# A change to a kernel

A Trainium2 kernel in raw Bass for eight cores. Each change is traced through the code before it is run; then its result is given, and at the end why.

## The inputs

From the reference program:

~~~python
D_MODEL = 2048
BATCH = 4
SEQ = 2048
DEPTH = 2
DEC_BATCH = 128
DEC_SEQ = 1
D_MIX_A = D_MODEL // 2
A_HEADS = 8
A_HEAD_DIM = D_MIX_A // A_HEADS
CHUNK = 128
D_MIX_B = D_MODEL // 2
POOL_WINDOWS = (2, 4, 8, 16)
POOL_GROUPS = 4
POOL_GROUP_DIM = D_MIX_B // POOL_GROUPS
POOL_BUF = 15
D_MIX_C = D_MODEL // 2
CONV_WIDTH = 31
CONV_BUF = CONV_WIDTH - 1
N_BRANCH = 3
N_IN = 2 * D_MIX_A + D_MIX_B + 2 * D_MIX_C + N_BRANCH * D_MODEL
D_FF = ((8 * D_MODEL // 3 + 255) // 256) * 256
LN_EPS = 1e-5
def setup_inputs(seed: int = 0) -> dict:
    key = jax.random.key(seed)
    ks = jax.random.split(key, 26)
    beta = (8.0 * DEPTH) ** -0.25
    def nrm(k, shape, scale):
        return jax.random.normal(k, shape, jnp.float32) * scale
    def gain(k, shape):
        return 1.0 + nrm(k, shape, 0.02)
    L = DEPTH
    return {
        "x_prompt": nrm(ks[0], (BATCH, SEQ, D_MODEL), 1.0),
        "x_sample": nrm(ks[1], (DEC_BATCH, DEC_SEQ, D_MODEL), 1.0),
        "state_pool": nrm(ks[2], (L, DEC_BATCH, POOL_BUF, D_MIX_B), 1.0),
        "state_conv": nrm(ks[3], (L, DEC_BATCH, CONV_BUF, D_MIX_C), 1.0),
        "w_in": nrm(ks[4], (L, D_MODEL, N_IN), D_MODEL ** -0.5),
        "b_in": nrm(ks[5], (L, N_IN), 0.02),
        "a_ln_g": gain(ks[6], (L, D_MIX_A)),
        "a_ln_b": nrm(ks[7], (L, D_MIX_A), 0.02),
        "a_ws": nrm(ks[8], (L, A_HEADS, CHUNK, CHUNK), 0.5 * CHUNK ** -0.5),
        "a_bs": 1.0 + nrm(ks[9], (L, A_HEADS, CHUNK), 0.1),
        "w_a_out": nrm(ks[10], (L, D_MIX_A, D_MODEL), beta * D_MIX_A ** -0.5),
        "b_w_group": nrm(ks[11], (L, POOL_GROUPS, POOL_GROUP_DIM, POOL_GROUP_DIM), POOL_GROUP_DIM ** -0.5),
        "b_scale": 1.0 + nrm(ks[12], (L, D_MIX_B), 0.1),
        "w_b_out": nrm(ks[13], (L, D_MIX_B, D_MODEL), beta * D_MIX_B ** -0.5),
        "c_w_dw": nrm(ks[14], (L, CONV_WIDTH, D_MIX_C), CONV_WIDTH ** -0.5),
        "c_b_dw": nrm(ks[15], (L, D_MIX_C), 0.02),
        "c_ln_g": gain(ks[16], (L, D_MIX_C)),
        "c_ln_b": nrm(ks[17], (L, D_MIX_C), 0.02),
        "w_c_out": nrm(ks[18], (L, D_MIX_C, D_MODEL), beta * D_MIX_C ** -0.5),
        "w_out": nrm(ks[19], (L, D_MODEL, D_MODEL), beta * D_MODEL ** -0.5),
        "ln1_g": gain(ks[20], (L, D_MODEL)),
        "ln1_b": nrm(ks[21], (L, D_MODEL), 0.02),
        "w_ffn_up": nrm(ks[22], (L, D_MODEL, 2 * D_FF), D_MODEL ** -0.5),
        "w_ffn_down": nrm(ks[23], (L, D_FF, D_MODEL), beta * D_FF ** -0.5),
        "ln2_g": gain(ks[24], (L, D_MODEL)),
        "ln2_b": nrm(ks[25], (L, D_MODEL), 0.02),
    }
~~~

## The kernel

This version passes the check below. Parts that the changes do not touch are left out, as marked.

~~~python
import numpy as np
from contextlib import ExitStack
import concourse.bass as bass
import concourse.mybir as mybir
from concourse.bass_utils import run_bass_kernel_spmd
F32 = mybir.dt.float32
BF16 = mybir.dt.bfloat16
AF = mybir.ActivationFunctionType
ALU = mybir.AluOpType
AX = mybir.AxisListType
D = 2048
NIN = 11264
# ... lines 13 to 28 left out
class Signal:
    def __init__(self, nc, stack, name, known):
        self.sem = stack.enter_context(nc.semaphore(name))
        self.name = name
        self.n = 0
        self.after = {}
        self.known = known
    def up(self, *key, by=1):
        self.n += by
        assert key not in self.after, (self.name, key)
        self.after[key] = self.n
        return by
    def at(self, *key):
        if self.known is None:
            return 1
        return self.known["sig", self.name][key]
# ... lines 45 to 48 left out
    def wait_ge(self, sig, value):
        if self.seen.get(sig.name, 0) < value:
            self.seen[sig.name] = value
            self.engine.wait_ge(sig.sem, value)
# ... lines 53 to 65 left out
        before = self.order[i - self.size] if i >= self.size else None
# ... lines 67 to 80 left out
        self.before = {}
# ... lines 82 to 86 left out
    def of(self, *key):
        return self.place[key]
    def give(self, sig, *key):
        assert key in self.place and key not in self.back, key
        self.back[key] = (sig, sig.n)
BB = (((0, 367), (367, 367), (734, 366)), ((0, 357), (357, 357), (714, 356)))
FB = (((0, 357), (357, 357), (714, 356)), ((0, 347), (347, 347), (694, 346)))
QB = (((0, 352), (352, 351), (703, 351)), ((30, 342), (372, 341), (713, 341)))
WIDTH = (1070, 1040)
X_PIECES = BB[0] + ((COL_F, 68),)
THIRDS = ((0, 16), (16, 16), (32, 12))
START_F = ((0, 0), (1, 0), (0, 1), (1, 1), (2, 0), (2, 1), (0, 2), (1, 2), (2, 2))
# ... lines 99 to 104 stand in the diff
    return [(8, COL_S, 16)] + ([(HALO_V, COL_H, 128)] if l == 0 else []) + [(t, t * 128, 128) for t in range(8)]
def panel_loads():
    for l in range(DEPTH):
        for key in (("c", 0), ("c", 1), ("b", 0), ("c", 2), ("c", 3), ("c", 4), ("b", 1), ("c", 5), ("b", 2), ("c", 6),
                    ("c", 7), ("b", 3)):
            yield (l,) + key
        yield from rest_of_layer(l)
def panel_releases():
    for l in range(DEPTH):
        for key in (("c", 0), ("c", 1), ("c", 2), ("b", 0), ("c", 3), ("b", 1), ("c", 4), ("c", 5), ("b", 2), ("c", 6),
                    ("c", 7), ("b", 3)):
            yield (l,) + key
# ... lines 117 to 147 left out
PACKED = packed_panels()
def emit(nc, known):
    def din(name, shape):
        return nc.dram_tensor(name, list(shape), F32, kind="ExternalInput").ap()
    def dout(name, shape):
        return nc.dram_tensor(name, list(shape), F32, kind="ExternalOutput").ap()
# ... lines 154 to 183 left out
    gkeep = [nc.dram_tensor(f"gkeep{i}", [128, 1088], BF16, kind="Internal").ap() for i in range(2)]
    xkeep = nc.dram_tensor("xkeep", [WIDTH[0], D], F32, kind="Internal").ap()
    with ExitStack() as st:
        def sb(name, shape, dt=F32):
            return st.enter_context(nc.sbuf_tensor(name, list(shape), dt))
# ... lines 189 to 205 left out
        stats = [sb(f"stats{i}", [128, 32]) for i in range(10)]
# ... lines 207 to 213 left out
        ps = [st.enter_context(nc.psum_tensor(f"ps{i}", [128, 512], F32)) for i in range(8)]
        psb = [p.bitcast(BF16) for p in ps]
# ... lines 216 to 228 left out
        glu = [part(xf_, i * 2176, [128, 1088], BF16) for i in range(2)]
# ... lines 230 to 232 left out
        shifted = part(xf_, A3, [128, 4, 1082], BF16)
# ... lines 234 to 249 left out
        vbf = part(xf_, A3, [128, 10, 1024], BF16)
# ... lines 251 to 268 left out
        def spread(ap, *dims):
            return bass.AP(ap.tensor, ap.offset, [list(ap.ap[0])] + [list(d) for d in dims])
# ... lines 271 to 282 left out
        xst = [signal(f"x{t}_stored") for t in range(9)]
# ... lines 284 to 288 left out
        full = signal("psum_full")
# ... lines 290 to 298 left out
        vb = signal("vbf_made")
# ... lines 300 to 306 left out
        glx = signal("glu_made")
        dg = signal("taps_made")
        wdl = signal("taps_loaded")
        gst = [signal(f"glu{i}_stored") for i in range(2)]
        shl = [signal(f"glu{i}_shifted") for i in range(2)]
        cv = signal("conv_made")
# ... lines 313 to 344 left out
        def _(pe):
# ... lines 346 to 365 left out
            def matmuls(Wv, K, o0, src, c0, n, *key):
                b = open_bank(*key)
                for k in range(K):
                    ins = pe.matmul(ps[b][:, 0:n], lhsT=Wv[:, k, o0:o0 + 128], rhs=src[:, k, c0:c0 + n],
                                    start=k == 0, stop=k == K - 1)
                ins.then_inc(full.sem, full.up(*key))
            def transposes(l, at, t):
                R = rows_of(0 if at == "in" else l, t)
# ... lines 374 to 397 left out
            def conv_pe(l, ch):
                W.wait_ge(dg, dg.at(l, ch))
                W.wait_ge(shl[ch % 2], shl[ch % 2].at(l, ch, 3))
                for i, (q0, n) in enumerate(QB[l]):
                    b = open_bank("cv", l, ch, i)
                    for m in range(8):
                        for g in range(4):
                            ins = pe.matmul(ps[b][32 * g:32 * g + 32, 0:n], lhsT=tapw[ch % 2][:, g * 8 + m, :],
                                            rhs=shifted[:, g, q0 + 4 * m:q0 + 4 * m + n],
                                            start=m == 0, stop=m == 7, tile_position=(0, 32 * g))
                    ins.then_inc(full.sem, full.up("cv", l, ch, i))
            def pool_mix(l, g):
                W.wait_ge(wgl, wgl.at(l, 3))
                W.wait_ge(pl, pl.at(l, 2 * g + 1))
                for dd in range(2):
                    for i, (c0, n) in enumerate(FB[l]):
                        matmuls(WG[:, 2 * g:2 * g + 2, :], 2, dd * 128, pooled, c0, n, "bm", l, 2 * g + dd, i)
            def branches_cb(l):
# ... lines 416 to 434 left out
                for ch in range(2, 8):
                    for i in range(3):
                        c_block(l, ch, i)
                    if ch % 2:
                        pool_mix(l, ch // 2 - 1)
                    if ch == 7:
                        conv_pe(l, 5)
                    for i in range(3):
                        b_block(l, ch - 1, i)
                    if ch < 7:
                        conv_pe(l, ch - 2)
                conv_pe(l, 6)
# ... lines 447 to 453 stand in the diff
                W.wait_ge(cas, cas.at(l, 7))
                for kind, src in (("sum", csum), ("sumsq", csq)):
                    b = open_bank(kind, l, j)
                    pe.matmul(ps[b][:, 0:n], lhsT=ones32[:, :], rhs=src[:, c0:c0 + n], start=True,
                              stop=True).then_inc(full.sem, full.up(kind, l, j))
            def v_tile(l, at, c0, R):
                for hh in range(2):
                    b = open_bank("v", l, at, hh)
                    pe.matmul(ps[b][0:R, 0:512], lhsT=sel[:, hh, 0:R], rhs=row[:, 0:512], start=True, stop=False)
                    for k in range(16):
                        need_panel(l, "v", hh, k // 8)
                        ins = pe.matmul(ps[b][0:R, 0:512], lhsT=xT[:, k, c0:c0 + R],
                                        rhs=panel(8, 512, l, "v", hh, k // 8)[:, k % 8, :], start=False, stop=k == 15)
                    ins.then_inc(full.sem, full.up("v", l, at, hh))
            def u_panel(l, p):
                need_panel(l, "u", p)
                for cc in range(2):
                    for i, (c0, n) in enumerate(FB[l]):
                        matmuls(panel(16, 256, l, "u", p), 16, cc * 128, xT, c0, n, "u", l, p * 2 + cc, i)
                slots.give(full, l, "u", p)
            def mix(l, h):
                for a in range(2):
                    b = open_bank("mix", l, h, a)
                    bias = spread(row[:, h % 4 * 128:h % 4 * 128 + 128], [0, 4], [1, 128])
                    pe.matmul(ps[b][:, 0:512].rearrange("p (a b) -> p a b", b=128), lhsT=sel[:, 2 + h // 4, :], rhs=bias,
# ... lines 479 to 485 stand in the diff
                W.wait_ge(vb, vb.at(l, 8))
                W.wait_ge(lnd, lnd.at(l, "v", 7))
                for hh in range(2):
                    b = open_bank("mix_s", l, hh)
                    pe.matmul(ps[b][:, 0:64].rearrange("p (a b) -> p a b", b=16), lhsT=sel[:, 2 + hh, :],
# ... lines 491 to 497 stand in the diff
                    b = open_bank("mix_h", l, hh)
                    pe.matmul(ps[b][:, 0:120].rearrange("p (a b) -> p a b", b=30), lhsT=sel[:, 2 + hh, :],
# ... lines 500 to 506 stand in the diff
                for half in range(2):
                    b = open_bank("rows", l, kind, half)
                    for c4 in range(4):
                        ins = pe.transpose(ps[b][0:n, c4 * 128:(c4 + 1) * 128], src[:, half * 4 + c4, :], ident[:, :])
                    ins.then_inc(full.sem, full.up("rows", l, kind, half))
            def branch_a(l):
                W.wait_ge(sell, sell.at("all"))
                W.wait_ge(mixw, mixw.at(l))
                need_xT(l, "in", 0, NTOK if l == 0 else WIDTH[0])
# ... lines 516 to 521 stand in the diff
                    for kh in range(2):
                        slots.give(full, l, "v", hh, kh)
                u_panel(l, 0)
                u_panel(l, 1)
                mix(l, 0)
                mix(l, 1)
                u_panel(l, 2)
                mix(l, 2)
                mix(l, 3)
                u_panel(l, 3)
                mix(l, 4)
                mix(l, 5)
                W.wait_ge(glx, glx.at(l, 7))
# ... lines 535 to 540 left out
            def merge(l):
                for dp in range(8):
                    for bi in BRANCHES:
                        src = (uT, bmix, cact)[bi]
                        for cc in range(2):
                            for i, (c0, n) in enumerate(FB[l]):
# ... lines 547 to 551 left out
                                elif bi == 1:
# ... lines 553 to 555 left out
                                matmuls(panel(8, 256, l, "br", dp, bi), 8, cc * 128, src, c0, n, "br", l, dp, bi, cc, i)
                        slots.give(full, l, "gate", dp, bi)
                        slots.give(full, l, "br", dp, bi)
            def out_tile(l, db, t):
                R = rows_of(l, t)
                b = open_bank("out", l, db, t)
                for k in range(16):
                    need_panel(l, "out", db, k // 8)
                    ins = pe.matmul(ps[b][0:R, 0:512], lhsT=merged[:, k, t * 128:t * 128 + R],
# ... lines 565 to 569 left out
            def down_tile(l, j, db, t):
                R = rows_of(l, t)
                f0, nf = THIRDS[j]
                b = open_bank("fd", l, j, db, t)
                for k in range(nf):
# ... lines 575 to 577 left out
                    ins = pe.matmul(ps[b][0:R, 0:512], lhsT=hT[:, k, t * 128:t * 128 + R],
# ... lines 579 to 636 left out
        def _(act):
            W = Waiter(act)
            def cast_x(l, at, t):
                order = (at, t) == ("mid", 0) or (at, t) == ("in", 0)
                R = rows_of(0 if at == "in" else l, t)
# ... lines 642 to 644 left out
                elif at == "mid":
# ... lines 646 to 649 left out
            def evict_xT(l, at, t):
                R = rows_of(0 if at == "in" else l, t)
                for half in range(2):
                    W.wait_ge(full, full.at("tr", l, at, t, half))
                    src = psb[banks.of("tr", l, at, t, half)][:, 0:1024].rearrange("p (k c) -> p k c", c=128)[:, :, 0:R]
                    act.copy(out=xT[:, half * 8:half * 8 + 8, t * 128:t * 128 + R],
                             in_=src).then_inc(xTs.sem, xTs.up(l, at, t, half))
                    banks.give(xTs, "tr", l, at, t, half)
            def std(l, at, t):
                R = rows_of(l, t) if at != "v" else 16 if t == 8 else 128
                W.wait_ge(st_, st_.at(l, at, t))
                act.activation(out=stats[t][0:R, 26:27], in_=stats[t][0:R, 25:26], func=AF.Sqrt, bias=epsT[0:R, 0:1],
                               scale=1.0).then_inc(sq_.sem, sq_.up(l, at, t))
            def sigmoid(func, bias, n, *key):
# ... lines 664 to 667 left out
                b = ps[banks.of(*key)][:, 0:n]
# ... lines 669 to 676 left out
            def hb_evict(l, ch, i):
# ... lines 678 to 683 left out
                elif l:
                    for t in (2, 3):
                        W.wait_ge(xst[t], xst[t].at(0))
                b = ps[banks.of("hb", l, ch, i)]
# ... lines 688 to 700 left out
                    ins.then_inc(hb.sem, hb.up(l, ch, i))
                banks.give(hb, "hb", l, ch, i)
            def conv_evict(l, ch):
                bias = PV(l, PV_CBD + ch)
                W.wait_ge(sts, sts.at(l))
                for i, (q0, n) in enumerate(QB[l]):
                    W.wait_ge(full, full.at("cv", l, ch, i))
                    b = ps[banks.of("cv", l, ch, i)]
                    m = 30 if q0 == 0 else 0
                    if m:
                        act.activation(out=conv[:, ch, COL_H:COL_E], in_=b[:, 0:30], func=AF.Identity, bias=bias, scale=1.0)
                    act.activation(out=conv[:, ch, q0 + m - 30:q0 + n - 30], in_=b[:, m:n], func=AF.Identity, bias=bias,
# ... lines 713 to 718 stand in the diff
                    for t in (4, 5, 6):
                        W.wait_ge(xst[t], xst[t].at(0))
                for dd in range(2):
                    ch = 2 * g + dd
                    for i, (c0, n) in enumerate(FB[l]):
                        W.wait_ge(full, full.at("bm", l, ch, i))
                        act.activation(out=bmix[:, ch, c0:c0 + n], in_=ps[banks.of("bm", l, ch, i)][:, 0:n], func=AF.Identity,
                                       scale=PV(l, PV_BSC + ch)).then_inc(bm.sem, bm.up(l, ch, i))
                        banks.give(bm, "bm", l, ch, i)
            def branches_cb(l):
                if l == 0:
                    for what, ch, i in START_C:
                        (c_gate if what == "c" else hb_evict)(l, ch, i)
                else:
# ... lines 733 to 739 left out
                    cast_x(l, "in", 5)
                    evict_xT(l, "in", 5)
                    c_gate(l, 0, 1)
                    cast_x(l, "in", 6)
                    c_gate(l, 1, 1)
                    evict_xT(l, "in", 6)
                    cast_x(l, "in", 7)
                    evict_xT(l, "in", 7)
                    hb_evict(l, 0, 0)
                    cast_x(l, "in", 8)
                    hb_evict(l, 0, 1)
                    evict_xT(l, "in", 8)
# ... lines 752 to 760 stand in the diff
                        conv_evict(l, 5)
                    for i in range(3):
# ... lines 763 to 773 stand in the diff
                    if n >= 2:
                        W.wait_ge(lnd, lnd.at(l, "v", v_tiles(l)[n - 2][0]))
                    if n == 2:
                        W.wait_ge(vb, vb.at(l, 8))
                        W.wait_ge(vstored, vstored.at(l))
                    act.activation(out=vraw[n % 2][0:R, hh * 512:hh * 512 + 512], in_=ps[banks.of("v", l, at, hh)][0:R, 0:512],
                                   func=AF.Gelu).then_inc(vr.sem, vr.up(l, at, hh))
                    banks.give(vr, "v", l, at, hh)
            def conv_square(l, ch):
                W.wait_ge(cv, cv.at(l, ch, 2))
                W.wait_ge(cvs, cvs.at(l, ch))
                if ch >= 2:
                    W.wait_ge(cas, cas.at(l, ch - 1))
                elif l:
                    for t in (7, 8):
                        W.wait_ge(xst[t], xst[t].at(0))
# ... lines 790 to 796 left out
            def conv_silu(l, j):
                c0, n = FB[l][j]
                W.wait_ge(pl, pl.at(l, 7))
                for ch in range(8):
                    W.wait_ge(cn, cn.at(l, j, ch))
                    act.activation(out=cact[:, ch, c0:c0 + n], in_=conv[:, ch, c0:c0 + n], func=AF.Silu, bias=PV(l, PV_CLB + ch),
                                   scale=PV(l, PV_CLG + ch)).then_inc(ca.sem, ca.up(l, j, ch))
            def gelu_u(l, p):
                for cc in range(2):
                    ch = p * 2 + cc
                    for i, (c0, n) in enumerate(FB[l]):
                        W.wait_ge(full, full.at("u", l, ch, i))
                        act.activation(out=uT[:, ch, c0:c0 + n], in_=ps[banks.of("u", l, ch, i)][:, 0:n], func=AF.Gelu,
                                       bias=PV(l, PV_BIN + ch), scale=1.0).then_inc(us.sem, us.up(l, ch, i))
                        banks.give(us, "u", l, ch, i)
            def copy_rows(l, n, i, kind):
                W.wait_ge(ca, ca.at(l, 2, 7))
                for half in range(2):
                    W.wait_ge(full, full.at("rows", l, kind, half))
                    act.copy(out=rowbuf[i][0:n, half * 512:half * 512 + 512],
                             in_=ps[banks.of("rows", l, kind, half)][0:n, 0:512]).then_inc(tev.sem, tev.up(l, kind, half))
                    banks.give(tev, "rows", l, kind, half)
            def branch_a(l):
# ... lines 820 to 836 stand in the diff
                W.wait_ge(cn, cn.at(l, 2, 7))
                for dp in range(8):
                    for bi in BRANCHES:
                        for cc in range(2):
                            for i, (c0, n) in enumerate(FB[l]):
                                sigmoid(AF.Sigmoid, PV(l, PV_BIN + 40 + bi * 16 + dp * 2 + cc), n, "gate", l, dp, bi, cc, i)
            def f_gate(l, f, i):
                sigmoid(AF.Silu, None, FB[l][i][1], "fg", l, f, i)
            def norm_start(l, kind, nl, at):
                std(l, kind, 0)
                std(l, kind, 1)
                cast_x(nl, at, 0)
# ... lines 849 to 898 left out
        def _(dve):
# ... lines 900 to 903 left out
            def ln_stats(l, at, t, R, pieces):
                s = stats[t]
# ... lines 906 to 908 left out
            def ln_mean(l, at, t, R, n):
                s = stats[t]
                dve.bn_aggr(out=s[0:R, 24:26], in_=s[0:R, 0:n * 6]).then_inc(st_.sem, st_.up(l, at, t))
            def ln_scale(l, at, t, R, src, g):
                s = stats[t]
                W.wait_ge(sq_, sq_.at(l, at, t))
                dve.reciprocal(out=s[0:R, 26:27], in_=s[0:R, 26:27]).then_inc(step.sem, step.up(step.n))
                stepped(dve.scalar_tensor_tensor(out=src, in0=src, scalar=s[0:R, 24:25], in1=g, op0=ALU.subtract, op1=ALU.mult))
            def ln_row(l, at, t):
                R = rows_of(l, t)
# ... lines 919 to 923 left out
                dve.scalar_tensor_tensor(out=xs, in0=xs, scalar=stats[t][0:R, 26:27], in1=slotf[slots.of(l, "ln", i + 1)][0:R, 0:D],
# ... lines 925 to 928 left out
            def evict_x(l, at, t, db, first, sig, *key):
                R = rows_of(l, t)
                W.wait_ge(full, full.at(*key))
                xs = x[0:R, t, db * 512:(db + 1) * 512]
                p = ps[banks.of(*key)][0:R, 0:512]
# ... lines 934 to 939 left out
            def x_stats(l, at, t, dbs, sig):
                R = rows_of(l, t)
# ... lines 942 to 958 left out
            def states(l):
# ... lines 960 to 962 left out
                if l:
                    for t in (3, 4):
                        W.wait_ge(xst[t], xst[t].at(0))
# ... lines 966 to 980 left out
            def glu_block(l, ch, i):
                c0, n = BB[l][i]
                g = gsig[(gs.at("cg", l, ch, i) - 1) % 3]
                G = glu[ch % 2]
# ... lines 985 to 987 left out
                if ch >= 2:
                    W.wait_ge(gst[ch % 2], gst[ch % 2].at(l, ch - 2))
                elif l:
                    W.wait_ge(xst[0], xst[0].at(0))
                p = ps[banks.of("cval", l, ch, i)]
# ... lines 993 to 1006 left out
                if i == 2:
                    lo = 0 if l == 0 else 30
                    W.wait_ge(gx, gx.n)
                    dve.tensor_scalar(out=G[:, lo:60], in0=G[:, lo:60], scalar1=mask[:, 0:1], scalar2=None,
                                      op0=ALU.mult).then_inc(glx.sem, glx.up(l, ch))
            def conv_sample(l, ch):
                W.wait_ge(sts, sts.at(l))
                W.wait_ge(glx, glx.at(l, ch))
                dve.scalar_tensor_tensor(out=conv[:, ch, COL_S:COL_H], in0=gtail[:, ch, 30:46], scalar=PV(l, PV_WDW + ch * 31 + 30),
                                         in1=convS[:, ch, :], op0=ALU.mult, op1=ALU.add).then_inc(cvs.sem, cvs.up(l, ch))
            def taps(l, ch):
                W.wait_ge(wdl, wdl.at(l))
                if ch >= 2:
                    W.wait_ge(full, full.at("cv", l, ch - 2, 2))
# ... lines 1021 to 1023 left out
            def pad_glu(l):
                if l:
                    W.wait_ge(xst[0], xst[0].at(0))
                for i in range(2):
                    ins = dve.memset(glu[i][:, 1084:1088], 0.0)
                stepped(ins)
            def pool_windows(l, ch):
                B = hbx[ch % 2]
                g = ch // 2
                w = POOL_W[g]
                lo = 0 if l == 0 else 30
                W.wait_ge(hb, hb.at(l, ch))
                if ch >= 2:
                    W.wait_ge(full, full.at("bm", l, 2 * g - 1, 2))
                elif l:
                    for t in (1, 2, 4):
                        W.wait_ge(xst[t], xst[t].at(0))
                stepped(dve.tensor_scalar(out=B[:, lo:45], in0=B[:, lo:45], scalar1=mask[:, 0:1], scalar2=None, op0=ALU.mult))
                cur = B
                off = lo
                for sh, dst in [(1, ptA), (2, ptB), (4, ptA), (8, ptB)][:g + 1]:
                    no = off + sh
                    stepped(dve.tensor_tensor(out=dst[:, no:1069], in0=cur[:, no:1069], in1=cur[:, off:1069 - sh], op=ALU.add))
                    cur = dst
                    off = no
                P = pooled[:, ch % 2, :]
                if l == 0:
                    dve.scalar_tensor_tensor(out=P[:, COL_H:COL_E], in0=cur[:, 15:45], scalar=1.0 / w, in1=B[:, 15:45],
                                             op0=ALU.mult, op1=ALU.subtract)
                dve.scalar_tensor_tensor(out=P[:, 16:NP], in0=cur[:, 61:1069], scalar=1.0 / w, in1=B[:, 61:1069],
                                         op0=ALU.mult, op1=ALU.subtract)
                stepped(dve.tensor_tensor(out=cur[:, 45:61], in0=cur[:, 45:61], in1=invc[:, g * 16:g * 16 + 16], op=ALU.mult))
                dve.tensor_tensor(out=P[:, 0:16], in0=cur[:, 45:61], in1=B[:, 45:61], op=ALU.subtract)
                W.wait_ge(sts, sts.at(l))
                hnew = hbtail[:, ch, 15:31]
                stepped(dve.tensor_tensor(out=poolS[:, ch, :], in0=poolS[:, ch, :], in1=hnew, op=ALU.add))
                dve.scalar_tensor_tensor(out=P[:, COL_S:COL_H], in0=poolS[:, ch, :], scalar=1.0 / w, in1=hnew, op0=ALU.mult,
                                         op1=ALU.subtract).then_inc(pl.sem, pl.up(l, ch))
                W.wait_ge(pl, pl.n)
            def branches_cb(l):
# ... lines 1064 to 1080 left out
                states(l)
                mix_weights(l)
                conv_sample(l, 0)
                conv_sample(l, 1)
                for ch in range(2, 8):
                    taps(l, ch - 2)
                    pool_windows(l, ch - 2)
                    for i in range(3):
                        glu_block(l, ch, i)
                    conv_sample(l, ch)
                    if ch >= 3:
                        conv_sums(l, ch - 3)
                taps(l, 6)
# ... lines 1094 to 1101 stand in the diff
                    W.wait_ge(vr, vr.at(l, at, hh))
                    ins = ln_stats(l, "v", at, R, [(hh, vraw[n % 2][0:R, hh * 512:hh * 512 + 512])])
                stepped(ins)
                ln_mean(l, "v", at, R, 2)
            def v_norm(l, n, at, R):
# ... lines 1107 to 1118 stand in the diff
                W.wait_ge(cas, cas.n)
                if ch == 1:
                    if l:
                        for t in (7, 8):
                            W.wait_ge(xst[t], xst[t].at(0))
                    dve.tensor_tensor(out=csum[:, 0:N], in0=conv[:, 0, 0:N], in1=conv[:, 1, 0:N], op=ALU.add)
                elif ch > 1:
                    dve.tensor_tensor(out=csum[:, 0:N], in0=csum[:, 0:N], in1=conv[:, ch, 0:N], op=ALU.add)
                if ch:
                    dve.tensor_tensor(out=csq[:, 0:N], in0=csq[:, 0:N], in1=sqbuf[:, 0:N],
                                      op=ALU.add).then_inc(cas.sem, cas.up(l, ch))
            def conv_mean(l, j):
                n = FB[l][j][1]
                mb, rb = meanb[j][:, 0:n], rstdb[j][:, 0:n]
                W.wait_ge(full, full.at("sum", l, j))
                stepped(dve.tensor_scalar(out=mb, in0=ps[banks.of("sum", l, j)][:, 0:n], scalar1=1.0 / 1024,
# ... lines 1135 to 1138 left out
                dve.scalar_tensor_tensor(out=rb, in0=ps[banks.of("sumsq", l, j)][:, 0:n], scalar=1.0 / 1024,
                                         in1=rb, op0=ALU.mult, op1=ALU.subtract).then_inc(var.sem, var.up(l, j))
                banks.give(var, "sumsq", l, j)
            def conv_norm(l, j):
                c0, n = FB[l][j]
                mb, rb = meanb[j][:, 0:n], rstdb[j][:, 0:n]
                for ch in range(8):
                    c = conv[:, ch, c0:c0 + n]
                    ins = dve.tensor_tensor(out=c, in0=c, in1=mb, op=ALU.subtract)
                    ins.then_inc(step.sem, step.up("c", l, j, ch))
                W.wait_ge(cstd, cstd.at(l, j))
                stepped(dve.reciprocal(out=rb, in_=rb))
                for ch in range(8):
                    c = conv[:, ch, c0:c0 + n]
                    dve.tensor_tensor(out=c, in0=c, in1=rb, op=ALU.mult).then_inc(cn.sem, cn.up(l, j, ch))
                W.wait_ge(cn, cn.n)
            def mix_evict(l, h):
                for i in range(3):
                    W.wait_ge(us, us.at(l, h, i))
                for a in range(2):
                    W.wait_ge(full, full.at("mix", l, h, a))
                    dst = uT[:, h, a * 512:a * 512 + 512]
                    dve.tensor_tensor(out=dst, in0=ps[banks.of("mix", l, h, a)][:, 0:512], in1=dst,
                                      op=ALU.mult).then_inc(mx.sem, mx.up(l, h, a))
                    banks.give(mx, "mix", l, h, a)
            def mix_tail(l):
                for kind, c0, n in (("mix_s", COL_S, 16), ("mix_h", COL_H, 30))[:2 - l]:
                    for hh in range(2):
                        W.wait_ge(full, full.at(kind, l, hh))
                        dst = uT[:, hh * 4:hh * 4 + 4, c0:c0 + n]
                        src = ps[banks.of(kind, l, hh)][:, 0:4 * n].rearrange("p (h c) -> p h c", c=n)
                        dve.tensor_tensor(out=dst, in0=src, in1=dst, op=ALU.mult).then_inc(mx.sem, mx.up(l, kind, hh))
                        banks.give(mx, kind, l, hh)
            def branch_a(l):
                vt = v_tiles(l)
                if l:
                    for t in (6, 7, 8):
                        W.wait_ge(xst[t], xst[t].at(0))
                for n, (at, c0, R) in enumerate(vt):
# ... lines 1178 to 1189 stand in the diff
            def merge(l):
                for dp in range(8):
                    for bi in BRANCHES:
                        for cc in range(2):
                            for i, (c0, n) in enumerate(FB[l]):
                                key = (l, dp, bi, cc, i)
                                g = gsig[(gs.at("gate", *key) - 1) % 3][:, 0:n]
                                W.wait_ge(gs, gs.at("gate", *key))
                                W.wait_ge(full, full.at("br", *key))
                                p = ps[banks.of("br", *key)][:, 0:n]
                                ma = macc[:, cc, c0:c0 + n]
                                if bi == 1:
# ... lines 1202 to 1228 left out
            def f_mult(l, f, i):
# ... lines 1230 to 1234 left out
                dve.tensor_tensor(out=hT[:, f - f0, c0:c0 + n], in0=ps[banks.of("fu", l, f, i)][:, 0:n], in1=g,
# ... lines 1236 to 1287 left out
        def _(pool):
# ... lines 1289 to 1301 left out
            def xT_piece(i):
                c0, n = X_PIECES[i]
                pool.dma_start(out=xT[:, :, c0:c0 + n], in_=xpc[i].rearrange("p (k n) -> p k n", n=n)).then_inc(xTl[i].sem, xTl[i].up("all", by=16))
            for key in panel_loads():
# ... lines 1306 to 1315 left out
                if key == (0, "b", 0):
                    xT_piece(3)
                    pool.dma_start(out=sel[:, :, :], in_=seld).then_inc(sell.sem, sell.up("all", by=16))
                if key == (1, "fd", 2, 0, 1):
                    W.wait_ge(full, full.at("fu", 1, 43, 2))
                    for n in range(6):
                        src = wpk[1, PACKED["fd", 2, 1 + n // 2, n % 2]][:, 0:3072]
                        pool.dma_start(out=ends[:, n * 3072:n * 3072 + 3072], in_=src).then_inc(endl[n].sem, endl[n].up("all", by=16))
                if key[1:] == ("c", 3):
                    if key[0]:
                        W.wait_ge(full, full.at("tr", 1, "in", 8, 1))
                    for g in range(4):
                        pool.dma_start(out=WG[:, 2 * g:2 * g + 2, :], in_=b_wg[key[0], g].rearrange("(c p) d -> p c d", p=128)
                                       ).then_inc(wgl.sem, wgl.up(key[0], g, by=16))
        @block.sync
        def _(sp):
            W = Waiter(sp)
            def mix_consts(l):
                if l:
                    W.wait_ge(xb, xb.at(l, "in", 5))
                    for t in (4, 5):
                        W.wait_ge(xst[t], xst[t].at(0))
                sp.dma_start(out=awf, in_=awsT[l].rearrange("p (h i) -> p h i", i=128)).then_inc(lc.sem, lc.up(l, 0, by=16))
                sp.dma_start(out=caus, in_=causd).then_inc(lc.sem, lc.up(l, 1, by=16))
                sp.dma_start(out=awH, in_=awsHd[l].rearrange("p (h i) -> p h i", i=30)).then_inc(lc.sem, lc.up(l, 2, by=16))
                sp.dma_start(out=causH, in_=causHd).then_inc(lc.sem, lc.up(l, 3, by=16))
                sp.dma_start(out=w00, in_=aw00[l].partition_broadcast(128)).then_inc(lc.sem, lc.up(l, 4, by=16))
                sp.dma_start(out=rst, in_=rowst[l]).then_inc(lc.sem, lc.up(l, 5, by=16))
            def load_states(l):
                if l:
                    W.wait_ge(xf, xf.at("fd", 0, 2, 3, 8))
                sp.dma_start(out=spool, in_=st_poolT[l].rearrange("p c b k -> p (c b k)")).then_inc(sld.sem, sld.up(l, 0, by=16))
                sp.dma_start(out=sconv, in_=st_convT[l].rearrange("p c b k -> p (c b k)")).then_inc(sld.sem, sld.up(l, 1, by=16))
            def store_rows(l):
                for half in range(2):
                    cols = slice(half * 512, half * 512 + 512)
                    W.wait_ge(tev, tev.at(l, "c", half))
                    sp.dma_start(out=o_conv_p[l][:, cols], in_=rowbuf[0][0:30, cols]).then_inc(rows.sem, rows.up(l, "cp", half, by=16))
                    sp.dma_start(out=o_conv_s[l][:, 29, cols], in_=rowbuf[0][30:46, cols]
                                 ).then_inc(rows.sem, rows.up(l, "cn", half, by=16))
                for half in range(2):
                    cols = slice(half * 512, half * 512 + 512)
                    W.wait_ge(tev, tev.at(l, "b", half))
# ... lines 1359 to 1381 stand in the diff
            sp.dma_start(out=mask[:], in_=maskd).then_inc(cst.sem, cst.up(2, by=16))
            sp.dma_start(out=invc[:], in_=invcd).then_inc(cst.sem, cst.up("all", by=16))
            for l in range(DEPTH):
                if l:
                    W.wait_ge(xst[1], xst[1].at(0))
                sp.dma_start(out=wdw4, in_=wdw4d[l]).then_inc(wdl.sem, wdl.up(l, by=16))
                if l == 0:
# ... lines 1389 to 1396 stand in the diff
                sp.dma_start(out=o_conv_s[l][:, 0:29, :], in_=st_conv[l][:, 1:30, :]).then_inc(moved.sem, moved.up("conv", l, by=16))
                W.wait_ge(lnd, lnd.at(l, "v", 8))
                sp.dma_start(out=o_v_s[l], in_=vraw[0][0:16, :]).then_inc(vstored.sem, vstored.up(l, by=16))
                store_rows(l)
                W.wait_ge(gx, gx.at("br", l, 7, 0, 1, 2))
                for t in range(9):
                    R = rows_of(l, t)
                    src = xkeep if l else xin
                    if l:
                        W.wait_ge(xst[t], xst[t].at(0))
                    sp.dma_start(out=x[0:R, t, :], in_=src[t * 128:t * 128 + R, :]).then_inc(xld[t].sem, xld[t].up(l, by=16))
                for t in range(9):
                    R = rows_of(l, t)
                    W.wait_ge(lnd, lnd.at(l, "ln2", t))
                    dst = xkeep[t * 128:t * 128 + R, :] if l == 0 else ys if t == 8 else yp[t * 128:t * 128 + 128, :]
                    sp.dma_start(out=dst, in_=x[0:R, t, :]).then_inc(xst[t].sem, xst[t].up(l, by=16))
            for t in range(9):
                W.wait_ge(xst[t], xst[t].at(1))
# ... lines 1415 to 1421 left out
def build_program():
    known = None
    for _ in range(2):
        nc = bass.Bass("TRN2", target_bir_lowering=False)
# ... lines 1426 to 1428 left out
def _prep_inputs(inp):
# ... lines 1430 to 1432 left out
    sp = f(inp["state_pool"])
# ... lines 1434 to 1478 left out
    for l in range(L):
        for key, i in PACKED.items():
# ... lines 1481 to 1483 left out
            elif kind == "f":
                p = [lay(w_up[l], 0, D, at[0] * 128, 128), lay(w_up[l], 0, D, DFF + at[0] * 128, 128)]
            elif kind == "b":
                p = [lay(w_in[l], 0, D, 2048 + at[0] * 256, 256)]
            elif kind == "v":
                p = [lay(w_in[l], at[1] * 1024, 1024, 1024 + at[0] * 512, 512)]
            elif kind == "u":
                p = [lay(w_in[l], 0, D, at[0] * 256, 256)]
            elif kind == "gate":
                p = [lay(w_in[l], 0, D, 5120 + at[1] * 2048 + at[0] * 256, 256)]
            elif kind == "br":
                p = [lay(w_br[at[1]][l], 0, 1024, at[0] * 256, 256)]
            elif kind == "out":
# ... lines 1497 to 1504 left out
    for c in range(NCORES):
# ... lines 1506 to 1511 left out
        stp = sp[:, c * 16:(c + 1) * 16].reshape(L, 16, 15, 8, 128).transpose(0, 4, 3, 1, 2)
# ... lines 1513 to 1515 left out
        for gq, w in enumerate(POOL_W):
            for tt in range(16):
                cntv = float(w) if half == 1 else float(min(tt + 1, w))
                invc[:, gq * 16 + tt] = 1.0 / cntv
# ... lines 1520 to 1522 left out
        m.update({"xin": xin, "mask": mask, "invc": invc,
                  "st_poolT": np.ascontiguousarray(stp), "st_convT": np.ascontiguousarray(stc),
                  "st_pool": np.ascontiguousarray(sp[:, c * 16:(c + 1) * 16]),
# ... lines 1526 to 1528 left out
def kernel(**inputs):
# ... lines 1530 to 1534 left out
    R = res.results
# ... lines 1536 to 1554 left out
~~~

## The check

Each version is built for the chip and then run in the instruction-level simulator with its race detector on. The run must end, and the outputs must be finite and agree with the reference within bounds. A version can fail by a data race, a semaphore race, a deadlock, NaN or inf, wrong values, a read of memory that it has not written, or a refusal by the build. The simulator fills memory that was never written with NaN and refuses most reads of bytes that still belong to an earlier tile.

## Change 1, to the kernel above

~~~diff
--- before.py
+++ after.py
@@ -99,6 +99,7 @@
 START_C = (("c", 0, 0), ("c", 1, 0), ("c", 0, 1), ("c", 1, 1), ("b", 0, 0), ("b", 0, 1), ("c", 0, 2), ("c", 1, 2), ("b", 0, 2))
 BRANCHES = (1, 2, 0)
 HALO_V = 9
+V_PLACE = (2, 3, 4, 5, 6, 7, 8, 9, 0, 1)
 def rows_of(l, t):
     return 128 if t < 8 else WIDTH[l] - NP
 def v_tiles(l):
@@ -447,7 +448,6 @@
                 for i in range(3):
                     b_block(l, 7, i)
                 conv_pe(l, 7)
-                pool_mix(l, 3)
             def conv_stats(l, j):
                 c0, n = FB[l][j]
                 W.wait_ge(consts, consts.at("eps"))
@@ -479,7 +479,7 @@
                               start=True, stop=False)
                     for tt in range(4):
                         W.wait_ge(lnd, lnd.at(l, "v", a * 4 + tt))
-                        ins = pe.matmul(ps[b][:, tt * 128:tt * 128 + 128], lhsT=vbf[:, a * 4 + tt, h * 128:(h + 1) * 128],
+                        ins = pe.matmul(ps[b][:, tt * 128:tt * 128 + 128], lhsT=vbf[:, V_PLACE[a * 4 + tt], h * 128:(h + 1) * 128],
                                         rhs=wmT[:, h, :], start=False, stop=tt == 3)
                     ins.then_inc(full.sem, full.up("mix", l, h, a))
             def mix_tail(l):
@@ -491,7 +491,7 @@
                               rhs=spread(row[:, 0:512], [128, 4], [0, 16]), start=True, stop=False)
                     for h4 in range(4):
                         h = hh * 4 + h4
-                        ins = pe.matmul(ps[b][:, h4 * 16:h4 * 16 + 16], lhsT=vbf[0:16, 8, h * 128:(h + 1) * 128],
+                        ins = pe.matmul(ps[b][:, h4 * 16:h4 * 16 + 16], lhsT=vbf[0:16, V_PLACE[8], h * 128:(h + 1) * 128],
                                         rhs=wdg[:, h, :], start=False, stop=h4 == 3)
                     ins.then_inc(full.sem, full.up("mix_s", l, hh))
                 for hh in range(2 if l == 0 else 0):
@@ -500,7 +500,7 @@
                               rhs=spread(row[:, 98:512], [128, 4], [1, 30]), start=True, stop=False)
                     for h4 in range(4):
                         h = hh * 4 + h4
-                        ins = pe.matmul(ps[b][:, h4 * 30:h4 * 30 + 30], lhsT=vbf[:, HALO_V, h * 128:(h + 1) * 128],
+                        ins = pe.matmul(ps[b][:, h4 * 30:h4 * 30 + 30], lhsT=vbf[:, V_PLACE[HALO_V], h * 128:(h + 1) * 128],
                                         rhs=wmH[:, h, :], start=False, stop=h4 == 3)
                     ins.then_inc(full.sem, full.up("mix_h", l, hh))
             def rows_out(l, src, n, kind):
@@ -516,6 +516,8 @@
                 for i, (at, c0, R) in enumerate(v_tiles(l)):
                     v_tile(l, at, c0, R)
                     if i == 0:
+                        pool_mix(l, 3)
+                    if i == 2:
                         for j in range(3):
                             conv_stats(l, j)
                 for hh in range(2):
@@ -713,6 +715,26 @@
                                    scale=1.0).then_inc(cv.sem, cv.up(l, ch, i))
                     banks.give(cv, "cv", l, ch, i)
                 conv_square(l, ch)
+            def keep_glu(l, ch):
+                i = ch % 2
+                lo = 30 * l
+                W.wait_ge(glx, glx.at(l, ch))
+                if ch >= 2:
+                    W.wait_ge(shl[i], shl[i].at(l, ch - 2, 3))
+                elif l:
+                    W.wait_ge(shl[i], shl[i].at(0, 6 + i, 3))
+                act.dma_start(out=gkeep[i][:, lo:1088], in_=glu[i][:, lo:1088]).then_inc(gst[i].sem, gst[i].up(l, ch, by=16))
+            def shift_glu(l, ch):
+                i = ch % 2
+                W.wait_ge(gst[i], gst[i].at(l, ch))
+                if ch:
+                    W.wait_ge(full, full.at("cv", l, ch - 1, 2))
+                elif l:
+                    for t in (6, 7, 8):
+                        W.wait_ge(xst[t], xst[t].at(0))
+                for s in range(4):
+                    src = bass.AP(gkeep[i].tensor, gkeep[i].offset + s, [[1088, 32], [32 * 1088, 4], [1, 1082]])
+                    act.dma_start(out=shifted[32 * s:32 * s + 32, :, :], in_=src).then_inc(shl[i].sem, shl[i].up(l, ch, s, by=16))
             def pool_mix_evict(l, g):
                 W.wait_ge(mixw, mixw.at(l))
                 if l:
@@ -752,9 +774,13 @@
                     c_gate(l, 0, 2)
                     c_gate(l, 1, 2)
                     hb_evict(l, 0, 2)
+                keep_glu(l, 0)
+                keep_glu(l, 1)
                 for ch in range(2, 8):
                     for i in range(3):
                         c_gate(l, ch, i)
+                    if ch == 2:
+                        shift_glu(l, 0)
                     if ch % 2:
                         pool_mix_evict(l, ch // 2 - 1)
                     if ch == 7:
@@ -763,11 +789,13 @@
                         hb_evict(l, ch - 1, i)
                     if ch < 7:
                         conv_evict(l, ch - 2)
+                    shift_glu(l, ch - 1)
+                    keep_glu(l, ch)
                 conv_evict(l, 6)
+                shift_glu(l, 7)
                 for i in range(3):
                     hb_evict(l, 7, i)
                 conv_evict(l, 7)
-                pool_mix_evict(l, 3)
             def gelu_v(l, n, at, R):
                 for hh in range(2):
                     W.wait_ge(full, full.at("v", l, at, hh))
@@ -820,17 +848,19 @@
                 vt = v_tiles(l)
                 for n, (at, c0, R) in enumerate(vt):
                     gelu_v(l, n, at, R)
+                    if n == 0:
+                        pool_mix_evict(l, 3)
                     if n:
                         std(l, "v", vt[n - 1][0])
-                    if n == 1:
+                    if n == 3:
                         for j in range(3):
                             conv_std(l, j)
-                    if n in (4, 6, 8):
-                        conv_silu(l, n // 2 - 2)
                 std(l, "v", 7)
                 W.wait_ge(lnd, lnd.at(l, "v", 7))
                 for p in range(4):
                     gelu_u(l, p)
+                    if p < 3:
+                        conv_silu(l, p)
                 copy_rows(l, 46, 0, "c")
                 copy_rows(l, 31, 1, "b")
             def merge(l):
@@ -1094,8 +1124,8 @@
                 taps(l, 7)
                 pool_windows(l, 6)
                 conv_sums(l, 5)
+                pool_windows(l, 7)
                 conv_sums(l, 6)
-                pool_windows(l, 7)
                 conv_sums(l, 7)
             def v_stats(l, n, at, R):
                 for hh in range(2):
@@ -1107,12 +1137,12 @@
                 src = vraw[n % 2][0:R, :]
                 W.wait_ge(vgl, vgl.at(l))
                 ln_scale(l, "v", at, R, src, vgb[0:R, 0, :])
-                ins = dve.scalar_tensor_tensor(out=src if at == 8 else vbf[0:R, at, :], in0=src, scalar=stats[at][0:R, 26:27],
+                ins = dve.scalar_tensor_tensor(out=src if at == 8 else vbf[0:R, V_PLACE[at], :], in0=src, scalar=stats[at][0:R, 26:27],
                                                in1=vgb[0:R, 1, :], op0=ALU.mult, op1=ALU.add)
                 ins.then_inc(lnd.sem, lnd.up(l, "v", at))
                 if at == 8:
                     W.wait_ge(lnd, lnd.n)
-                    dve.tensor_copy(out=vbf[0:R, 8, :], in_=src).then_inc(vb.sem, vb.up(l, 8))
+                    dve.tensor_copy(out=vbf[0:R, V_PLACE[8], :], in_=src).then_inc(vb.sem, vb.up(l, 8))
             def conv_sums(l, ch):
                 N = WIDTH[l]
                 W.wait_ge(sqs, sqs.at(l, ch))
@@ -1178,12 +1208,12 @@
                     v_stats(l, n, at, R)
                     if n:
                         v_norm(l, n - 1, vt[n - 1][0], vt[n - 1][2])
-                    if n == 0:
+                    if n == 2:
                         for j in range(3):
                             conv_mean(l, j)
-                    if n in (3, 5, 7):
-                        conv_norm(l, n // 2 - 1)
                 v_norm(l, len(vt) - 1, 7, 128)
+                for j in range(3):
+                    conv_norm(l, j)
                 for h in range(8):
                     mix_evict(l, h)
                 mix_tail(l)
@@ -1359,23 +1389,6 @@
                     sp.dma_start(out=o_pool_p[l][:, cols], in_=rowbuf[1][0:15, cols]).then_inc(rows.sem, rows.up(l, "pp", half, by=16))
                     sp.dma_start(out=o_pool_s[l][:, 14, cols], in_=rowbuf[1][15:31, cols]
                                  ).then_inc(rows.sem, rows.up(l, "all" if half else "pn", by=16))
-            def shift_glu(l, ch):
-                i = ch % 2
-                W.wait_ge(glx, glx.at(l, ch))
-                if ch >= 2:
-                    W.wait_ge(shl[i], shl[i].at(l, ch - 2, 3))
-                elif l:
-                    W.wait_ge(shl[i], shl[i].n)
-                    for t in (6, 7, 8):
-                        W.wait_ge(xst[t], xst[t].at(0))
-                lo = 30 * l
-                sp.dma_start(out=gkeep[i][:, lo:1088], in_=glu[i][:, lo:1088]).then_inc(gst[i].sem, gst[i].up(l, ch, by=16))
-                W.wait_ge(gst[i], gst[i].at(l, ch))
-                if ch:
-                    W.wait_ge(full, full.at("cv", l, ch - 1, 2))
-                for s in range(4):
-                    src = bass.AP(gkeep[i].tensor, gkeep[i].offset + s, [[1088, 32], [32 * 1088, 4], [1, 1082]])
-                    sp.dma_start(out=shifted[32 * s:32 * s + 32, :, :], in_=src).then_inc(shl[i].sem, shl[i].up(l, ch, s, by=16))
             sp.dma_start(out=ident4[:], in_=ident4d).then_inc(cst.sem, cst.up("id4", by=16))
             sp.dma_start(out=pv[:], in_=pvec.rearrange("l p n -> p l n")).then_inc(cst.sem, cst.up(0, by=16))
             sp.dma_start(out=ident[:], in_=identd).then_inc(cst.sem, cst.up(1, by=16))
@@ -1389,8 +1402,6 @@
                     W.wait_ge(xTl[2], xTl[2].at("all"))
                 load_states(l)
                 mix_consts(l)
-                for ch in range(8):
-                    shift_glu(l, ch)
                 W.wait_ge(full, full.at("bm", l, 7, 2))
                 sp.dma_start(out=vgb, in_=rowv[l].partition_broadcast(128)).then_inc(vgl.sem, vgl.up(l, by=16))
                 sp.dma_start(out=o_pool_s[l][:, 0:14, :], in_=st_pool[l][:, 1:15, :]).then_inc(moved.sem, moved.up("pool", l, by=16))
~~~

### Trace

1. Hunks, in order.
 - `V_PLACE` is new: ten entries, a permutation of 0..9.
 - PE `branches_cb` drops its closing `pool_mix(l, 3)`.
 - `mix`, `mix_tail` (two places) and DVE `v_norm` (two places) index `vbf` through `V_PLACE`.
 - PE `branch_a` issues `pool_mix(l, 3)` after v tile 0, and `conv_stats` after tile index 2 instead of 0.
 - ACT gains `keep_glu` and `shift_glu`: DMAs over `glu`, `gkeep`, `shifted`, with `gst` and `shl`.
 - ACT `branches_cb` calls them and drops `pool_mix_evict(l, 3)`.
 - ACT `branch_a` runs that eviction at n = 0, `conv_std` at n = 3, and `conv_silu(p)` after `gelu_u(p)`, p < 3.
 - DVE moves `pool_windows(l, 7)` ahead of `conv_sums(l, 6)`, `conv_mean` to n = 2, and `conv_norm` behind the last `v_norm`.
 - SP loses `shift_glu` and its loop.

2. Index check. Tiles 0..7 go to 2..9, tile 8 to 0, halo tile 9 to 1. Writer `vbf[0:R, V_PLACE[at], :]` and the readers `V_PLACE[a * 4 + tt]`, `V_PLACE[8]`, `V_PLACE[HALO_V]` agree. The tile 8 copy and its reader both use place 0. At layer 1 no halo tile is made, and `mix_tail` skips `mix_h`, so place 1 is unread there.

3. `vbf` and `shifted` both start at `A3`. `shifted` is 4 × 1082 × 2 = 8656 bytes; a `vbf` place is 2048 bytes, so places 0 to 4 overlap it, and now the earliest norms write there. Can `v_norm(0)` write place 0 while `conv_pe(l, 7)` reads? `v_norm(0)` needs `sq_` from ACT's `std` at n = 1, which follows `gelu_v(1)` and its wait for `full` of v tile 1. PE issues that tile after `conv_pe(l, 7)`, and the Trainium skill's TensorE page says matmuls complete in program order. The overlap is ordered.

4. Stats now lie behind tile index 2. Which places can be written before PE reads `csum` and `csq`? `v_norm(0)` (place 0), and `v_norm(1)`, which needs `std` after `gelu_v(2)`: place 1 at layer 0, place 2 at layer 1. Place 2 ends at 6144, inside the 8656 bytes of `shifted`. `shifted` is live while `conv_sums` accumulates, so the sums cannot lie there. `v_norm(2)` needs `gelu_v(3)`, whose matmuls follow `conv_stats` on PE. The order of `V_PLACE` fits this exactly.

5. ACT DMA sequence, first trip. `keep_glu(0)` waits `glx(l,0)`, copies to `gkeep[0]`, raises `gst[0]` by 16; `keep_glu(1)` does the same on slot 1. DVE needs `c_gate(1,2)` for `glx(1)`, already issued on ACT, so no loop. At ch = 2: three `c_gate`s, then `shift_glu(0)` waits `gst`, so the DRAM write has landed before it is read. Four DMAs take `shl[0]` to 64, and `conv_pe` waits `shl.at(l, ch, 3)`, the full 64. The Trainium skill's DMA page says only the full increment proves landing, which this respects.

6. Middle trip, ch = 4. `glu_block(4)` waits `gst[0]` of ch 2, issued at the end of ACT's ch = 2 trip. `conv_evict(2)` needs `conv_pe(2)`, hence `shl` of 2, issued at the end of trip 3. `shift_glu(3)` then waits `full` for cv 2; `keep_glu(4)` waits `shl[0]` of ch 2, complete, so `gkeep[0]` has been read. No backward dependency appears.

7. Last trip. ch = 7: `conv_evict(5)`; `shift_glu(6)` waits cv 5, already evicted; `keep_glu(7)` waits `glx(7)`, fed by `c_gate(7)`. Then `conv_evict(6)`, `shift_glu(7)`, `hb_evict(7)`, `conv_evict(7)`. PE runs `conv_pe(6)`, b block 7, `conv_pe(7)` in matching order.

8. Semaphore meetings on `shl[i]`: can increments for ch + 2 satisfy PE's wait for ch? `shift_glu(ch+2)` waits for cv of ch + 1, which PE raises after its wait for ch. At layer 1, `keep_glu` waits `shl[i].at(0, 6 + i, 3)`. `gst[i]` rises again only after `glx(ch+2)`, which DVE raises after its own `gst` wait. Both are ordered. HWDGE may be issued from ACT.

9. The DVE swap: does `pool_windows(7)` ahead of `conv_sums(6)` deadlock? It waits `hb(l,7)`; ACT gets there past `conv_square(6)`, which waits `cas(l,5)`. `conv_sums(5)` precedes `pool_windows(7)`. It also waits bm 5, from `pool_mix(2)`. No cycle.

10. Early `gelu_v(0)`: it no longer follows `pool_mix_evict(3)`. Is DVE still in `pool_windows(7)` when `vraw[0]` is written? ACT first passes `conv_square(7)`, which waits `cas(l,6)`; that now follows `pool_windows(7)` and its `W.wait_ge(pl, pl.n)`. DVE is therefore finished. PE may still read `pooled` in `pool_mix(3)`, though; whether `vraw` shares bytes with `pooled` is set in omitted lines.

11. Banks near the move: v0 opens 2, bm 6, v1 2, v2 2, stats 6, v3 2. With a ring of eight, v1 reuses v0's banks, v2 and the stats reuse bm and v1 banks, and v3 reuses v2's. Their releases by `gelu_v` and `pool_mix_evict(3)` come earlier on ACT than anything waiting on these tiles. v4 needs stats banks, released by `conv_mean` behind `v_norm(1)`; `gelu_v(3)` needs only `lnd` of index 1. No cycle.

12. `conv_std` at n = 3 waits on DVE's `conv_mean` at n = 2, which precedes `v_norm(2)`. `conv_norm` waits `cstd`, issued long before. ACT's `conv_silu(0)` waits `cn(0)`, and DVE reaches `conv_norm` without any u or mix result. `mix_evict` comes later, and `gelu_u(1)` frees the u banks after `cn(0)`. The chain is acyclic, and `copy_rows` waits `ca(2,7)`, made at p = 2.

13. Lifetimes lengthened: `meanb` and `rstdb` now span the `v_norm` writes from `v_norm(2)` on, and `uT` may be written before `conv_norm` finishes. Their addresses are left out, so no overlap is shown or excluded.

14. Removed SP waits. SP's `vgb` load still waits bm (7,2); PE raises that after `conv_pe(7)`, itself behind `shl` and `gst` of ch 7, so the lost xst and `gst` waits hold transitively. `v_norm(0)` waits `vgl`; bm (7,2) needs `pl(7)`, `wgl` and freed banks, behind v tile 0 on PE, and none of these needs `vgl`, so SP is not blocked. The x loads follow `gx` of the merge, behind the ACT waits.

15. Weighing: no printed line gives a fault. The riskiest access is the early `v_norm` write into bytes of `shifted`, closed by `W.wait_ge(full, full.at("v", l, at, hh))` before `std`. What remains is unseen aliasing of `vraw`, `uT`, `meanb` and `rstdb`, which would show as a data race or as wrong values. The forecast is a pass.

Verdict before the run: it passes the check (chance of passing: 77 in 100).

### Result

The version passed the check. It also gave the right result on a Trainium2 chip.

## Why change 1 passed

A near version failed with a data race:

~~~text
RaceCondition: Single-core race (core 0)
READ(x) without proper synchronization with prior op WRITE(x) which is DVE instruction #218, but this READ is only synchronized with DVE instructions through #208.
Prior Instruction I-31264 : DVE TensorCopy out=[dt.bfloat16@x_set+33872:[[36864, 16], [1, 1024]]] in=[dt.float32@x_set:[[18432, 16], [1, 1024]]]  update:S[vbf_made]++1
Current Instruction I-2291 :  PE Matmult out=[dt.float32@ps3_set:[[512, 128], [1, 356]]] in=[dt.float32@x_set+16788:[[18432, 128], [1, 356]], dt.float32@ones32_set:[[128, 128], [1, 128]]] start_tensor_calc=True stop_tensor_calc=True tile_size=(128, 128) tile_position=(0, 0)  update:S[psum_full]++1
~~~

From that version to this one (the hunks that bear on the fault; 3 others are left out):

~~~diff
--- before.py
+++ after.py
@@ -100,4 +100,5 @@
 BRANCHES = (1, 2, 0)
 HALO_V = 9
+V_PLACE = (2, 3, 4, 5, 6, 7, 8, 9, 0, 1)
 def rows_of(l, t):
     return 128 if t < 8 else WIDTH[l] - NP
@@ -1137,10 +1138,10 @@
                 W.wait_ge(vgl, vgl.at(l))
                 ln_scale(l, "v", at, R, src, vgb[0:R, 0, :])
-                ins = dve.scalar_tensor_tensor(out=src if at == 8 else vbf[0:R, at, :], in0=src, scalar=stats[at][0:R, 26:27],
+                ins = dve.scalar_tensor_tensor(out=src if at == 8 else vbf[0:R, V_PLACE[at], :], in0=src, scalar=stats[at][0:R, 26:27],
                                                in1=vgb[0:R, 1, :], op0=ALU.mult, op1=ALU.add)
                 ins.then_inc(lnd.sem, lnd.up(l, "v", at))
                 if at == 8:
                     W.wait_ge(lnd, lnd.n)
-                    dve.tensor_copy(out=vbf[0:R, 8, :], in_=src).then_inc(vb.sem, vb.up(l, 8))
+                    dve.tensor_copy(out=vbf[0:R, V_PLACE[8], :], in_=src).then_inc(vb.sem, vb.up(l, 8))
             def conv_sums(l, ch):
                 N = WIDTH[l]
~~~

The easiest break is the first v tile's copy, now made before the conv statistics have been read. In the kernel before the change `conv_stats` ran at `i == 0`, ahead of v tile 1 on PE. `v_norm(0)` was then ordered behind it through `gelu_v(1)`'s `full` wait. At `i == 2` that order is gone.

The message gives the bytes. The DVE copy writes bf16 element 33872, bytes 67744 to 69792. As place 8 this puts `A3` at 51360. PE reads fp32 element 16788, bytes 67152 to 68576. With `ones32` and width 356 it is the third `conv_stats` piece of layer 0, so this buffer (`csum` or `csq`, not named) starts at 64296. That is `A3` + 12936, and 67744 to 68576 overlap.

`V_PLACE = (2, 3, 4, 5, 6, 7, 8, 9, 0, 1)` sends the tiles normed early to places 0 and 1 (layer 1: 0 and 2), within the first 6144 bytes. Those belong to `shifted`, 8656 bytes, whose last reader `conv_pe(l, 7)` precedes v tile 1 on PE. Every later place waits for v tile 3 or beyond, issued after `conv_stats`.

The rule is from the code and the message: bytes that one engine reads and another engine reuses need a wait covering their last reader.

The trace in hindsight. Step 4 decided it, with step 3: it counted which norms run before PE reads the sums and found their places inside `shifted`. It located the sums without their addresses, from `shifted` being live while they accumulate; the message's offsets confirm this for the buffer read. Steps 10 and 13 left `vraw` against `pooled`, and `meanb`, `rstdb` and `uT`, open on left-out addresses; the passing run reports no race there. Step 11 took the bank ring partly from left-out lines. Step 15 named the write into `shifted` as riskiest; the near version shows that the sums were the other half of that choice.

To carry over. When a reader is moved later past writers that reuse its memory, list the writers that can now precede it and check that their places lie in bytes whose last reader is already ordered before them.
